# A change to a kernel

A Trainium2 kernel in raw Bass. Each change is traced through the code before it is run; then its result is given, and at the end why.

## The inputs

From the reference program:

~~~python
D_MODEL = 1024
BATCH = 1
SEQ = 256
DEPTH = 1
HEAD_DIM = 64
MOBA_HEADS = 8
MOBA_BLOCK = 256
MOBA_TOPK = 3
MOBA_Q_CHUNK = 16
SWA_Q_HEADS = 8
SWA_KV_HEADS = 2
SWA_WINDOW = 128
MEM_LEN = 256
XATTN_HEADS = 4
XATTN_HEAD_DIM = 128
N_GROUPS = 4
EXPERTS_PER_GROUP = 8
EXPERT_TOPK = 2
D_EXPERT = 256
RMS_EPS = 1e-6
NEG = -1e30
MOBA_WIDTH = MOBA_HEADS * HEAD_DIM
SWA_Q_WIDTH = SWA_Q_HEADS * HEAD_DIM
SWA_KV_WIDTH = SWA_KV_HEADS * HEAD_DIM
IN_SPLITS = (MOBA_WIDTH, MOBA_WIDTH, MOBA_WIDTH,
             SWA_Q_WIDTH, SWA_KV_WIDTH, SWA_KV_WIDTH,
             D_MODEL, D_MODEL)
IN_WIDTH = sum(IN_SPLITS)
kernel_name = "hybrid_moba_swa_gated_hiermoe"
_drawn_inputs = setup_inputs
def setup_inputs(seed: int = 0) -> dict:
    key = jax.random.key(seed)
    ks = jax.random.split(key, 24)
    L, D = DEPTH, D_MODEL
    f32 = jnp.float32
    nrm = lambda k, shape, fan_in: jax.random.normal(k, shape, f32) * (fan_in ** -0.5)
    gain = lambda k, shape: 1.0 + 0.02 * jax.random.normal(k, shape, f32)
    return {
        "x": jax.random.normal(ks[0], (BATCH, SEQ, D), f32),
        "mem": jax.random.normal(ks[1], (BATCH, MEM_LEN, D), f32),
        "mix_norm_g": gain(ks[2], (L, D)),
        "w_in": nrm(ks[3], (L, D, IN_WIDTH), D),
        "moba_out_w": nrm(ks[4], (L, MOBA_WIDTH, D), MOBA_WIDTH),
        "swa_out_w": nrm(ks[5], (L, SWA_Q_WIDTH, D), SWA_Q_WIDTH),
        "swa_sinks": 0.5 * jax.random.normal(ks[6], (L, SWA_Q_HEADS), f32),
        "mix_out_w": nrm(ks[7], (L, D, D), D),
        "xattn_norm_g": gain(ks[8], (L, D)),
        "mem_norm_g": gain(ks[9], (L, D)),
        "xattn_wq": nrm(ks[10], (L, D, XATTN_HEADS * XATTN_HEAD_DIM), D),
        "xattn_wkv": nrm(ks[11], (L, D, 2 * XATTN_HEADS * XATTN_HEAD_DIM), D),
        "xattn_wo": nrm(ks[12], (L, XATTN_HEADS * XATTN_HEAD_DIM, D), XATTN_HEADS * XATTN_HEAD_DIM),
        "ffn_norm_g": gain(ks[13], (L, D)),
        "router_group_w": nrm(ks[14], (L, D, N_GROUPS), D),
        "router_group_b": 0.01 * jax.random.normal(ks[15], (L, N_GROUPS), f32),
        "router_expert_w": nrm(ks[16], (L, D, N_GROUPS * EXPERTS_PER_GROUP), D),
        "router_expert_b": 0.01 * jax.random.normal(ks[17], (L, N_GROUPS * EXPERTS_PER_GROUP), f32),
        "expert_w_gate": nrm(ks[18], (L, N_GROUPS, EXPERTS_PER_GROUP, D, D_EXPERT), D),
        "expert_w_up": nrm(ks[19], (L, N_GROUPS, EXPERTS_PER_GROUP, D, D_EXPERT), D),
        "expert_w_down": nrm(ks[20], (L, N_GROUPS, EXPERTS_PER_GROUP, D_EXPERT, D), D_EXPERT),
        "final_norm_g": gain(ks[21], (D,)),
    }
def setup_inputs(seed=0):
    import zlib
    import numpy as np
    out = dict(_drawn_inputs(seed))
    spreads = {}
    factors = {'xattn_norm_g': 8.0,
     'mem_norm_g': 8.0,
     'router_group_b': 200.0,
     'router_expert_b': 42.488,
     'final_norm_g': 20.814,
     'ffn_norm_g': 8.0}
    for name, (base, spread) in spreads.items():
        noise = np.random.default_rng([zlib.crc32(name.encode()), seed]).standard_normal(out[name].shape)
        drawn = base * np.exp(spread * noise) if base else spread * noise
        out[name] = __import__('jax').numpy.asarray(drawn.astype(out[name].dtype))
    for name, factor in factors.items():
        out[name] = (out[name] * factor).astype(out[name].dtype)
    return out
~~~

## The kernel

This version passes the check below. Parts that the changes do not touch are left out, as marked.

~~~python
from contextlib import ExitStack
import concourse.bass as bass
from concourse import mybir
P = 128
def hybrid_layer(nc, x, mem, mix_norm_g, w_in, moba_out_w, swa_out_w, swa_sinks, mix_out_w, xattn_norm_g,
                 mem_norm_g, xattn_wq, xattn_wkv, xattn_wo, ffn_norm_g, router_group_w, router_group_b,
                 router_expert_w, router_expert_b, expert_w_gate, expert_w_up, expert_w_down,
                 final_norm_g, out):
    F32, F32R = mybir.dt.float32, mybir.dt.float32r
    I32, U32 = mybir.dt.int32, mybir.dt.uint32
    ALU, ACT, AX = mybir.AluOpType, mybir.ActivationFunctionType, mybir.AxisListType
    T, D = x.shape[1], x.shape[2]
    TT, KD = T // P, D // P
    HD, HEADS, WINDOW = 64, 8, 128
    PAIRS = HEADS // 2
    XH = 4
    XSCALE = float(P) ** -0.5
    NG, EPG = expert_w_gate.shape[1], expert_w_gate.shape[2]
    NE, FE = NG * EPG, expert_w_gate.shape[4]
    KF = FE // P
    WIN = 32
    QE = P // WIN
    QUADS = NE // QE
    ROUNDS = T // WIN
    EPS, NEG, BIG = 1e-6, -1e30, -3e38
    UNLISTED = 1000
    CW = 256
    HK = 4
    SK = T + WINDOW
# ... lines 30 to 36 left out
    def both_halves(w, col):
        return [w[:, h * HK:(h + 1) * HK, col:col + CW] for h in range(2)]
# ... lines 39 to 52 left out
    NC, NH = len(kinds), len(halves)
    at = {k: kinds.index(k) for k in kinds}
    last = {k: NC - 1 - kinds[::-1].index(k) for k in kinds}
    ON_DVE = {"merge": 1, "mix": 1, "xo": 2}
    def evac_count(c):
        if kinds[c] in ON_DVE:
            return sum(ON_DVE.get(k, 0) for k in kinds[:c + 1])
        return sum(k not in ON_DVE for k in kinds[:c + 1])
    NW, NS = 3, 3
    GU_CHUNKS, MOE_CHUNKS = KD, KD + KF * 2
    BODY_QUADS = 4
    BODIES, BODY_CHUNKS = QUADS // BODY_QUADS, BODY_QUADS * MOE_CHUNKS
    SLOTS = 22
    def slot_of_chunk(i):
        return i % SLOTS
    def loads_of_slot(s):
        return sum(slot_of_chunk(i) == s for i in range(BODY_CHUNKS))
    def landed(i, body):
        s = slot_of_chunk(i)
        nth = sum(slot_of_chunk(n) == s for n in range(i))
        return body * (32 * loads_of_slot(s)) + 32 * (nth + 1)
    def previous_user(i):
        users = [n for n in range(BODY_CHUNKS) if slot_of_chunk(n) == slot_of_chunk(i)]
        return users[users.index(i) - 1] if users.index(i) else users[-1] - BODY_CHUNKS
    RUN = 4
    KH = KD // RUN
# ... lines 79 to 82 left out
    with ctx:
        place = [(nc.sbuf_base + 63) // 64 * 64]
        def region(nbytes):
            place[0] += nbytes
            assert place[0] <= nc.sbuf_usable_end
            return place[0] - nbytes
        def sb(name, shape, dt, offset=None):
            n = 4
            for s in shape[1:]:
                n *= s
            offset = region((n + 31) // 32 * 32) if offset is None else offset
            return nc.alloc_sbuf_tensor_at(name, shape, dt, offset=offset)
        slot_at = [region(8192) for _ in range(11)]
        mem_raw = sb("mem_raw", [P, TT, D], F32, slot_at[8])
        mixT_hi = sb("mixT_hi", [P, 2 * PAIRS, T], F32R, slot_at[9])
        mixT_lo = sb("mixT_lo", [P, 2 * PAIRS, T], F32R, slot_at[10])
        w_at = region(NW * HK * CW * 4)
        w_raw = sb("w_raw", [P, NW, HK, CW], F32, w_at)
        w_hi = sb("w_hi", [P, NS, HK, CW], F32R)
        w_lo = sb("w_lo", [P, NS, HK, CW], F32R)
        xres = sb("xres", [P, TT, D], F32)
        xn_at = region(8192)
        xn = sb("xn", [P, TT, D], F32, xn_at)
        r1 = region(16384)
        hT_hi = sb("hT_hi", [P, KD, T], F32R, r1)
        hT_lo = sb("hT_lo", [P, KD, T], F32R, r1 + 8192)
        mgT_hi = sb("mgT_hi", [P, KD, T], F32R, r1)
        mgT_lo = sb("mgT_lo", [P, KD, T], F32R, r1 + 8192)
        h2T_hi = sb("h2T_hi", [P, KD, T], F32R, slot_at[9])
        h2T_lo = sb("h2T_lo", [P, KD, T], F32R, slot_at[10])
# ... lines 113 to 131 left out
        sc_at = region(6144 + 3072)
        scores = sb("scores", [P, 2, 2, SK], F32, sc_at)
        probT = sb("probT", [P, 2, SK], F32, sc_at + 6144)
        g_rows = sb("g_rows", [4 * KD, P], F32, sc_at)
        xprob = sb("xprob", [P, XH, TT, T], F32, sc_at)
        h3T = sb("h3T", [P, KD, T], F32, sc_at)
        ones_r = sb("ones_r", [P, P], F32R, sc_at + 8192)
        below_r = sb("below_r", [P, P], F32R, sc_at + 8192 + 512)
        slot_at += [xn_at, sc_at]
        slots = [sb(f"moe_slot{s}", [P, 2048], F32, a) for s, a in enumerate(slot_at)]
        assert len(slots) == SLOTS
        moe_x = sb("moe_x", [P, KD, P], F32, r1 + 8192)
        sel = sb("sel", [P, TT, QE, WIN], F32, r1 + 12288)
        sel_norm = sb("sel_norm", [P, TT, QE, WIN], F32, sc_at + 8192)
        selw = sb("selw", [P, TT, QE, WIN], F32, r1 + 13312)
        selwT = sb("selwT", [P, T], F32, r1 + 14336)
        silu_g = sb("silu_g", [P, FE], F32, r1 + 15360)
        hid = sb("hid", [P, FE], F32, r2 + 16384)
        hidT = sb("hidT", [P, KF, P], F32, r2 + 17408)
        fin_g = sb("fin_g", [P, D], F32, slot_at[10])
        rt = w_at
        def small(name, shape, dt=F32):
            nonlocal rt
            n = 4
            for s in shape[1:]:
                n *= s
            rt += (n + 31) // 32 * 32
            assert rt <= w_at + HK * CW * 4
            return nc.alloc_sbuf_tensor_at(name, shape, dt, offset=rt - (n + 31) // 32 * 32)
# ... lines 161 to 175 left out
        ident = sb("ident", [P, P], F32)
# ... lines 177 to 190 left out
        mean_sq = sb("mean_sq", [P, 4 + 1, TT, 2], F32)
        mean_eps, rnorm = (sb(n, [P, 4 + 1, TT], F32) for n in ("mean_eps", "rnorm"))
# ... lines 193 to 199 left out
        PJ, SC, PT, PO = ([ctx.enter_context(nc.psum_tensor(f"{n}{i}", [P, 512], F32)) for i in range(2)]
                          for n in ("proj", "score", "probt", "attno"))
        LOGIT, LISTED, COUNTS = SC[0], SC[1], SC[0]
        ACC = ((PO[0], PJ[1]), (PO[1], PT[1]))
        HID_T, SEL_T = PT[0][:, 0:KF * P], SC[1][:, 0:T]
        NT_BANKS = (PT[0], PT[1], SC[0], SC[1])
        NT_BANKS3 = (SC[0], SC[1], PT[1], PO[1])
        def sem(name):
            return ctx.enter_context(nc.semaphore(name))
# ... lines 209 to 218 left out
        sq_done, ms_done, rs_done, xn_done, x0n_done = (
            sem(n) for n in ("sq_done", "ms_done", "rs_done", "xn_done", "x0n_done"))
# ... lines 221 to 230 left out
        h3_act, h3_dve, r_ew, r_weight, r_posm, r_slots, w_step, logits_ps = (
            sem(n) for n in ("h3_act", "h3_dve", "r_ew", "r_weight", "r_posm", "r_slots", "w_step", "logits_ps"))
        r_step, r_top, r_exp, r_mask, pos_ps, trips_set = (
            sem(n) for n in ("r_step", "r_top", "r_exp", "r_mask", "pos_ps", "trips_set"))
        sel_made, gather_ps, moe_x_sb, selT_ps, selT_sb, chunk_used, silu_done, hid_done = (
            sem(n) for n in ("sel_made", "gather_ps", "moe_x_sb", "selT_ps", "selT_sb", "chunk_used",
                             "silu_done", "hid_done"))
        hidT_ps, hidT_sb, y_act, y_dve, y0_ps = (
            sem(n) for n in ("hidT_ps", "hidT_sb", "y_act", "y_dve", "y0_ps"))
        slots_moved = sem("slots_moved")
        back_ps = [[sem(f"back_ps{t}{half}") for half in range(2)] for t in range(TT)]
        fin_xg, fin_act, fin_dve, out_done = (sem(n) for n in ("fin_xg", "fin_act", "fin_dve", "out_done"))
        block = ctx.enter_context(nc.Block())
        MEM_NORM, X2_NORM, X3_NORM = 1, 2, 3
        V1 = last["vx"]
        def sq_count(n, t):
            return 2 * n + t + 1 if n in (0, MEM_NORM) else 4 + 4 * (n - X2_NORM) + 3 + t
        STEPS = HEADS + 3
        FIRST_UNDER = 6
        XS_BANKS = (SC[0], SC[1], PO[0], PO[1])
        UNITS = 2 * PAIRS
        def s_max_count(j):
            return 2 * min(j + 1, PAIRS) + 4 * max(j + 1 - PAIRS, 0)
        def s_exp_count(j):
            return 4 * min(j + 1, PAIRS) + 5 * max(j + 1 - PAIRS, 0)
        @block.sync
        def _(sp):
            for t in range(TT):
                sp.dma_start(xres[:, t], x[0, t * P:(t + 1) * P, :]).then_inc(x_in[t], 16)
            for i, g in enumerate((mix_norm_g, mem_norm_g, xattn_norm_g, ffn_norm_g)):
                sp.dma_start(g_rows[i * KD:(i + 1) * KD, :], g[0].rearrange("(k p) -> k p", p=P)).then_inc(gain_in, 16)
            def load_half(g):
                if g >= NW:
                    sp.wait_ge(lo_done, g - NW + 1)
                sp.dma_start(w_raw[:, g % NW], halves[g]).then_inc(w_in_sem[g % NW], 16)
            def load_experts(i, body):
                q, c = divmod(i, MOE_CHUNKS)
                s, e0 = slot_of_chunk(i), (body * BODY_QUADS + q) * QE
                if c < GU_CHUNKS:
                    kh, e = divmod(c, QE)
                    dst = slots[s][:].rearrange("p (j n) -> p j n", j=2)
                    sp.dma_start(dst[:, 0:1], wg_v[kh, :, bass.ds(e0 + e, 1), :]).then_inc(moe_in[s], 16)
                    sp.dma_start(dst[:, 1:2], wu_v[kh, :, bass.ds(e0 + e, 1), :]).then_inc(moe_in[s], 16)
                else:
                    kt, pair = divmod(c - GU_CHUNKS, 2)
                    dst = slots[s][:].rearrange("p (e d) -> p e d", e=2)
                    for i in range(2):
                        sp.dma_start(dst[:, i:i + 1], wd_v[kt, :, bass.ds(e0 + 2 * pair + i, 1), :])\
                            .then_inc(moe_in[s], 16)
            for g in range(NW):
                load_half(g)
            sp.dma_start(gains_moe[:], ffn_norm_g[0].rearrange("(h p r) -> p h r", p=P, r=RUN)).then_inc(gm_in, 16)
            sp.dma_start(mem_raw[:], mem[0].rearrange("(t p) d -> p t d", p=P)).then_inc(mem_in, 16)
            sp.dma_start(wr[:, :, 0:NG], router_group_w[0].rearrange("(k p) n -> p k n", p=P)).then_inc(wr_in, 16)
# ... lines 285 to 309 left out
            load_experts(15, 0)
            sp.wait_ge(half_done, NH - 1)
            load_experts(16, 0)
            sp.wait_ge(half_done, NH)
            for i in range(17, 20):
                load_experts(i, 0)
            sp.wait_ge(sq_done, sq_count(X3_NORM, TT - 1))
            load_experts(20, 0)
            sp.wait_ge(logits_ps, 1)
            load_experts(21, 0)
            for i in range(SLOTS, BODY_CHUNKS):
                sp.wait_ge(chunk_used, previous_user(i) + 1)
                load_experts(i, 0)
            sp.wait_ge(trips_set, 1)
            total = sp.value_load(trips[0:1, 0:1], min_val=BODIES, max_val=BODIES * ROUNDS)
            with sp.Fori(1, total) as body:
                for i in range(BODY_CHUNKS):
                    sp.wait_ge(chunk_used, body * BODY_CHUNKS + previous_user(i) + 1)
                    load_experts(i, body % BODIES)
            sp.wait_ge(sel_made, total * (3 * BODY_QUADS))
            sp.dma_start(fin_g[:], final_norm_g.rearrange("(a n) -> a n", a=1).broadcast_to([P, D]))\
                .then_inc(fin_in, 16)
            for t in range(TT):
                for half, scaled in ((1, fin_dve), (0, fin_act)):
                    cols = slice(half * 512, (half + 1) * 512)
                    sp.wait_ge(scaled, t + 1)
                    sp.dma_start(out[0, t * P:(t + 1) * P, cols], xres[:, t, cols]).then_inc(out_done, 16)
            sp.wait_ge(out_done, 16 * 2 * TT)
        @block.gpsimd
        def _(pool):
            pool.memset(ident[:], 0.0).then_inc(c_misc, 1)
            pool.memset(mean_sq[:], 0.0)
            pool.memset(ones[:], 1.0).then_inc(c_ones, 1)
# ... lines 343 to 346 left out
            for kind in range(2):
                pool.iota(dist[:, kind, 0:P], [[1, P]], base=0, channel_multiplier=-1,
                          allow_small_or_imprecise_dtypes=True).then_inc(c_misc, 1)
                pool.iota(dist[:, kind, P:SK], [[1, T]], base=-P, channel_multiplier=-1,
                          allow_small_or_imprecise_dtypes=True).then_inc(c_misc, 1)
            pool.wait_ge(c_misc, 6)
            for kind in range(2):
# ... lines 354 to 360 left out
            pool.iota(iota_e[:], [[1, NE]], base=0, channel_multiplier=0,
                      allow_small_or_imprecise_dtypes=True).then_inc(c_misc, 1)
            pool.iota(iota_rw[:], [[WIN, ROUNDS]], base=UNLISTED, channel_multiplier=0,
                      allow_small_or_imprecise_dtypes=True).then_inc(c_misc, 1)
            pool.wait_ge(c_ones, 1)
            pool.affine_select(out=below[:], in_=ones[:], compare_op=ALU.is_gt, fill=0.0, base=0,
                               pattern=[[1, P]], channel_multiplier=-1).then_inc(c_misc, 1)
            def inverse_root(n):
                for t in range(TT):
                    pool.wait_ge(ms_done, 2 * n + t + 1)
                    pool.tensor_tensor(rnorm[:, n, t:t + 1], mean_eps[:, n, t:t + 1], mhalf[:, 0:1], ALU.pow)\
                        .then_inc(rs_done, 1)
# ... lines 373 to 396 left out
            def then(op):
                nonlocal written
                op.then_inc(w_step, 1)
                written += 1
                pool.wait_ge(w_step, written)
# ... lines 402 to 411 left out
        def _(act):
# ... lines 413 to 417 left out
            act.dma_start(br[:, NG:NG + NE], router_expert_b).then_inc(small_in, 16)
            def squares(n, src, t, half, junk=xn):
                cols = slice(half * 512, (half + 1) * 512)
                act.activation(junk[:, t, cols], src, ACT.Square, scale=float(D) ** -0.5,
                               accum_out=mean_sq[:, n, t, half:half + 1]).then_inc(sq_done, 1)
            def whole_squares(n, rows, t):
                act.activation(xn[:, t], rows[:, t], ACT.Square, scale=float(D) ** -0.5,
                               accum_out=mean_sq[:, n, t, 0:1]).then_inc(sq_done, 1)
            def row_squares(n, rows, t, half):
                squares(n, rows[:, t, half * 512:(half + 1) * 512], t, half)
            def unit_hi(n, hi, u):
                act.wait_ge(nt_ps, 4 * n + u + 1)
                for i in range(2):
                    k = 2 * u + i
                    op = act.activation(hi[:, k], NT_BANKS[u][:, i * T:(i + 1) * T], ACT.Copy,
                                        scale=gains[:, n, k:k + 1])
                op.then_inc(nt_hi, 1)
            def split_hi(g):
                if g >= NH:
                    return
                act.wait_ge(w_in_sem[g % NW], 16 * (g // NW + 1))
                if g >= NS:
                    act.wait_ge(half_done, g - NS + 1)
                act.activation(w_hi[:, g % NS], w_raw[:, g % NW], ACT.Copy).then_inc(hi_done, 1)
            def evacuate(c):
                k, i, src = kinds[c], kinds[:c].count(kinds[c]), PJ[c % 2]
# ... lines 444 to 469 left out
            def exponentials(j):
                b = j % 2
                act.wait_ge(s_max, s_max_count(j))
                for tt in range(TT):
                    cols = slice(0, P) if tt == 0 else slice(P, SK)
                    for hh in range(2):
                        i = 2 * tt + hh
                        act.activation(scores[:, b, hh, cols], scores[:, b, hh, cols], ACT.Exp,
                                       bias=nmax[:, b, tt, hh:hh + 1], accum_out=rsum[:, b, i:i + 1]).then_inc(s_exp, 1)
                if j >= PAIRS:
                    act.activation(sink_exp[:, b], sink_arg[:, b], ACT.Exp).then_inc(s_exp, 1)
            def prob_out(j):
                act.wait_ge(pt_ps, j + 1)
                if j:
                    act.wait_ge(pv_ps, j)
                for hh in range(2):
                    act.activation(probT[:, hh], PT[hh][:, 0:SK], ACT.Copy).then_inc(pt_sb, 1)
            def mix_out_hi(j):
                act.wait_ge(pv_ps, j + 1)
                act.activation(mixT_hi[:, j], PO[j % 2][:, 0:T], ACT.Copy).then_inc(mix_hi, 1)
# ... lines 490 to 520 left out
            def sigmoids(m):
                for g in (0, KD):
                    act.activation(gates[:, g + 2 * m:g + 2 * m + 2], gates[:, g + 2 * m:g + 2 * m + 2],
                                   ACT.Sigmoid).then_inc(sig_done, 1)
# ... lines 525 to 529 left out
            def merged_hi(m):
                act.wait_ge(mg_sum, m + 1)
                act.activation(mgT_hi[:, 2 * m:2 * m + 2], gates[:, 2 * m:2 * m + 2], ACT.Copy).then_inc(mg_hi, 1)
# ... lines 533 to 540 left out
            def step(c):
                split_hi(2 * c + 2)
                split_hi(2 * c + 3)
                if kinds[c] not in ON_DVE:
                    evacuate(c)
# ... lines 546 to 564 left out
            def xexponentials(h):
                act.wait_ge(xs_max, 2 * h + 2)
                for tt in range(TT):
                    act.activation(xprob[:, h, tt], XS_BANKS[h][:, tt * T:(tt + 1) * T], ACT.Exp,
                                   scale=xscale[:, tt:tt + 1], bias=xnmax[:, h, tt:tt + 1],
                                   accum_out=xsum[:, h, tt:tt + 1]).then_inc(xs_exp, 1)
            xexponentials(0)
            split_hi(2 * V1 + 2)
# ... lines 573 to 577 left out
            def ox_out_hi(h):
                act.wait_ge(xpv_ps, h + 1)
                act.activation(oxT_hi[:, h], PO[h % 2][:, 0:T], ACT.Copy).then_inc(ox_hi, 1)
            for h in range(XH):
                if h % 2 == 0:
                    act.wait_ge(xpt_ps, h + 1)
                    if h:
                        act.wait_ge(xpv_ps, h - 1)
                    act.activation(xpT[:, 0], PT[0][:], ACT.Copy).then_inc(xpt_act, 1)
                if h:
                    ox_out_hi(h - 1)
# ... lines 589 to 591 left out
            def h3_out(u):
                act.wait_ge(nt_ps, 4 * X3_NORM + u + 1)
                act.activation(h3T[:, 2 * u:2 * u + 2], NT_BANKS3[u][:].rearrange("p (k q) -> p k q", k=2),
                               ACT.Copy).then_inc(h3_act, 1)
            h3_out(0)
            act.wait_ge(ev_dve, evac_count(NC - 1) - 2)
            for t in range(TT):
                row_squares(X3_NORM, xres, t, 0)
            h3_out(2)
            act.wait_ge(ev_dve, evac_count(NC - 1))
            for t in range(TT):
                row_squares(X3_NORM, xres, t, 1)
            for t in range(TT):
                act.wait_ge(r_top, t + 1)
                act.activation(g_exp[:, t], g_log[:, t, 0:NG], ACT.Exp, bias=g_neg[:, t:t + 1],
                               accum_out=g_sum[:, t:t + 1]).then_inc(r_exp, 1)
            for t in range(TT):
                act.wait_ge(r_top, TT + t + 1)
                act.activation(e2[:, t:t + 1], e_top[:, t, 1:2], ACT.Exp, bias=e_neg[:, t:t + 1]).then_inc(r_exp, 1)
            act.wait_ge(trips_set, 1)
            total = act.value_load(trips[0:1, 0:1], min_val=BODIES, max_val=BODIES * ROUNDS)
            with act.Fori(0, total) as body:
                for q in range(BODY_QUADS):
# ... lines 615 to 619 left out
                        .then_inc(hidT_sb, 1)
                    act.wait_ge(y0_ps, n + 1)
                    act.activation(y_sb[:, 0:512], SC[0][:], ACT.Copy).then_inc(y_act, 1)
            for half in range(2):
                for t in range(TT):
                    act.wait_ge(back_ps[t][half], total * BODY_QUADS)
                    squares(4, ACC[t][half][:], t, half, xres)
            for t in range(TT):
                act.wait_ge(fin_xg, t + 1)
                act.wait_ge(rs_done, 2 * 4 + t + 1)
                act.activation(xres[:, t, 0:512], moe_x[:, 4 * t:4 * t + 4].rearrange("p k s -> p (k s)"), ACT.Copy,
                               scale=rnorm[:, 4, t:t + 1]).then_inc(fin_act, 1)
        @block.vector
        def _(dve):
            def means(n, t):
                dve.wait_ge(sq_done, sq_count(n, t))
                dve.tensor_scalar(mean_eps[:, n, t:t + 1], mean_sq[:, n, t, 0:1], mean_sq[:, n, t, 1:2], EPS,
                                  ALU.add, ALU.add).then_inc(ms_done, 1)
            def normalise(n, src, tiles=range(TT)):
                for t in range(TT):
                    means(n, t)
                for t in tiles:
                    dve.wait_ge(rs_done, 2 * n + t + 1)
                    dve.tensor_scalar(xn[:, t], src[:, t], rnorm[:, n, t:t + 1], None, ALU.mult).then_inc(xn_done, 1)
            def unit_lo(n, hi, lo, u):
                dve.wait_ge(nt_hi, 4 * n + u + 1)
                for i in range(2):
                    k = 2 * u + i
                    op = dve.scalar_tensor_tensor(out=lo[:, k], in0=NT_BANKS[u][:, i * T:(i + 1) * T],
                                                  scalar=gains[:, n, k:k + 1], in1=hi[:, k].bitcast(F32),
                                                  op0=ALU.mult, op1=ALU.subtract)
                op.then_inc(nt_lo, 1)
            def split_lo(g):
                if g >= NH:
                    return
                dve.wait_ge(hi_done, g + 1)
                dve.tensor_tensor(w_lo[:, g % NS], w_raw[:, g % NW], w_hi[:, g % NS].bitcast(F32), ALU.subtract)\
                    .then_inc(lo_done, 1)
# ... lines 658 to 682 left out
            def inverse_sums(j):
                b = j % 2
                dve.wait_ge(s_exp, s_exp_count(j))
                if j >= PAIRS:
                    dve.tensor_tensor(rsum[:, b], rsum[:, b], sink_exp[:, b], ALU.add).then_inc(c_sink, 1)
                    sunk[0] += 1
                    dve.wait_ge(c_sink, 1 + sunk[0])
                dve.reciprocal(rinv[:, b], rsum[:, b]).then_inc(s_inv, 1)
            def mix_out_lo(j):
                dve.wait_ge(mix_hi, j + 1)
                dve.tensor_tensor(mixT_lo[:, j], PO[j % 2][:, 0:T], mixT_hi[:, j].bitcast(F32), ALU.subtract)\
                    .then_inc(mix_lo, 1)
# ... lines 695 to 728 left out
            def merged_lo(m):
                dve.wait_ge(mg_hi, m + 1)
                dve.tensor_tensor(mgT_lo[:, 2 * m:2 * m + 2], gates[:, 2 * m:2 * m + 2],
                                  mgT_hi[:, 2 * m:2 * m + 2].bitcast(F32), ALU.subtract).then_inc(mg_lo, 1)
# ... lines 733 to 749 left out
            def add_residual(src, col):
                dst = xres[:, :, col:col + CW]
                dve.tensor_tensor(dst, dst, src[:].rearrange("p (t n) -> p t n", t=TT), ALU.add).then_inc(ev_dve, 1)
            def step(c):
                split_lo(2 * c + 2)
                split_lo(2 * c + 3)
# ... lines 756 to 774 left out
            def x_maxima(h):
                dve.wait_ge(xs_ps, h + 1)
                dve.tensor_reduce(xmax[:, h], XS_BANKS[h][:].rearrange("p (t m) -> p t m", t=TT), axis=AX.X,
                                  op=ALU.max).then_inc(xs_max, 1)
                dve.wait_ge(xs_max, 2 * h + 1)
                dve.scalar_tensor_tensor(out=xnmax[:, h], in0=xmax[:, h], scalar=-1.0, in1=xscale[:], op0=ALU.mult,
                                         op1=ALU.mult).then_inc(xs_max, 1)
            def x_inverse_sums(h):
                dve.wait_ge(xs_exp, 2 * h + 2)
                dve.reciprocal(xinv[:, h], xsum[:, h]).then_inc(xs_inv, 1)
# ... lines 785 to 794 left out
            def ox_out_lo(h):
                dve.wait_ge(ox_hi, h + 1)
                dve.tensor_tensor(oxT_lo[:, h], PO[h % 2][:, 0:T], oxT_hi[:, h].bitcast(F32), ALU.subtract)\
                    .then_inc(ox_lo, 1)
# ... lines 799 to 810 left out
            def h3_out(u):
                dve.wait_ge(nt_ps, 4 * X3_NORM + u + 1)
                dve.tensor_copy(h3T[:, 2 * u:2 * u + 2], NT_BANKS3[u][:].rearrange("p (k q) -> p k q", k=2))\
                    .then_inc(h3_dve, 1)
# ... lines 815 to 824 left out
            def mark(ts, op):
                op.then_inc(r_step, 1)
                steps[0] += 1
                for t in ts:
                    done[t] = steps[0]
            def after(ts):
                dve.wait_ge(r_step, max(done[t] for t in ts))
# ... lines 832 to 891 left out
            dve.wait_ge(r_posm, 1)
            dve.tensor_scalar(slot_of[:], posm[:], -float(UNLISTED), None, ALU.add).then_inc(r_slots, 1)
            after(both_tiles)
            mark(both_tiles, dve.tensor_scalar(over[:, 0:ROUNDS - 1], iota_rw[:, 1:ROUNDS], cmax[:], float(UNLISTED),
# ... lines 896 to 898 left out
            after(both_tiles)
            dve.tensor_scalar(trips[:], nover[:], float(BODIES), float(BODIES), ALU.mult, ALU.add).then_inc(trips_set, 1)
            dve.wait_ge(r_slots, 1)
            rnorm_bc = rnorm[:, X3_NORM].unsqueeze(2).unsqueeze(3).broadcast_to([P, TT, QE, WIN])
            iota_s = iota_e[:, 0:WIN].unsqueeze(1).unsqueeze(1).broadcast_to([P, TT, QE, WIN])
            dve.wait_ge(c_gain, 3)
            def one_hots(experts, made):
                dve.tensor_tensor(sel[:], slot_of[:, :, experts].unsqueeze(3).broadcast_to([P, TT, QE, WIN]),
                                  iota_s, ALU.is_equal).then_inc(sel_made, 1)
                dve.wait_ge(sel_made, made + 1)
                dve.tensor_tensor(sel_norm[:], sel[:], rnorm_bc, ALU.mult).then_inc(sel_made, 1)
            dve.wait_ge(gm_in, 16)
            one_hots(slice(0, QE), 0)
            dve.wait_ge(trips_set, 1)
            total = dve.value_load(trips[0:1, 0:1], min_val=BODIES, max_val=BODIES * ROUNDS)
            with dve.Fori(0, total) as body:
                for q in range(BODY_QUADS):
                    n = body * BODY_QUADS + q
                    experts = bass.ds((body % BODIES) * (BODY_QUADS * QE) + q * QE, QE)
                    for half in range(2):
                        dve.wait_ge(gather_ps, n * 2 + half + 1)
                        dve.tensor_tensor(moe_x[:, half * 4:half * 4 + 4],
                                          SC[half][:].rearrange("p (k s) -> p k s", k=4),
                                          gains_moe[:, half].unsqueeze(2)
                                          .broadcast_to([P, 4, P]), ALU.mult).then_inc(moe_x_sb, 1)
                    dve.wait_ge(r_weight, TT)
                    dve.tensor_tensor(selw[:], sel[:], wboth[:, :, experts].unsqueeze(3)
                                      .broadcast_to([P, TT, QE, WIN]), ALU.mult).then_inc(sel_made, 1)
                    dve.tensor_scalar(slot_of[:, :, experts], slot_of[:, :, experts], -float(WIN), None, ALU.add)\
                        .then_inc(slots_moved, 1)
                    dve.wait_ge(slots_moved, n + 1)
                    dve.wait_ge(silu_done, n + 1)
                    dve.tensor_tensor(hid[:], silu_g[:], PJ[0][:, FE:2 * FE], ALU.mult).then_inc(hid_done, 1)
                    dve.wait_ge(selT_ps, n + 1)
                    dve.tensor_copy(selwT[:], SEL_T).then_inc(selT_sb, 1)
                    next_body = (body + (q + 1) // BODY_QUADS) % BODIES
                    one_hots(bass.ds(next_body * (BODY_QUADS * QE) + (q + 1) % BODY_QUADS * QE, QE), n * 3 + 3)
                    dve.wait_ge(chunk_used, n * MOE_CHUNKS + MOE_CHUNKS)
                    dve.tensor_copy(y_sb[:, 512:], SC[1][:]).then_inc(y_dve, 1)
            dve.wait_ge(fin_in, 16)
            for t in range(TT):
                dve.wait_ge(sq_done, sq_count(X3_NORM, TT - 1) + t + 1)
                dve.tensor_tensor(moe_x[:, 4 * t:4 * t + 4].rearrange("p k s -> p (k s)"), ACC[t][0][:],
                                  fin_g[:, 0:512], ALU.mult).then_inc(fin_xg, 1)
            for t in range(TT):
                means(4, t)
            for t in range(TT):
                dve.wait_ge(rs_done, 2 * 4 + t + 1)
                dve.scalar_tensor_tensor(out=xres[:, t, 512:], in0=ACC[t][1][:], scalar=rnorm[:, 4, t:t + 1],
                                         in1=fin_g[:, 512:], op0=ALU.mult, op1=ALU.mult).then_inc(fin_dve, 1)
        @block.tensor
        def _(pe):
            def transpose_unit(banks, src, u, t):
                for i in range(2):
                    k = 2 * u + i
                    op = pe.transpose(banks[u][:, i * T + t * P:i * T + (t + 1) * P], src[:, t, k * P:(k + 1) * P],
                                      ident[:])
                return op
            def transpose_normalised(ready):
                for units in ((0, 1), (2, 3)):
                    for t in range(TT):
                        pe.wait_ge(*ready[t])
                        for u in units:
                            op = transpose_unit(NT_BANKS, xn, u, t)
                            if t == TT - 1:
                                op.then_inc(nt_ps, 1)
            def transpose_residual(banks, u, added_count):
                pe.wait_ge(ev_dve, added_count)
                for t in range(TT):
                    op = transpose_unit(banks, xres, u, t)
                op.then_inc(nt_ps, 1)
            def product(ps, a, b, start, stop):
                pe.matmul(ps, a[0], b[0], start=start, stop=False, skip_group_check=True)
                pe.matmul(ps, a[0], b[1], start=False, stop=False, skip_group_check=True)
                return pe.matmul(ps, a[1], b[0], start=False, stop=stop, skip_group_check=True)
            def half_chunk(g, hi, lo, ready=None, before=0, tiles=1):
# ... lines 975 to 978 left out
                if h == 0 and c >= 2:
                    pe.wait_ge(ev_dve if kinds[c - 2] in ON_DVE else ev_act, evac_count(c - 2))
                if g == 2 * at["merge"] + 1:
                    pe.wait_ge(nt_lo, 4 * MEM_NORM + 2)
# ... lines 983 to 985 left out
                for k in range(HK):
                    if ready is not None and k % tiles == 0:
                        pe.wait_ge(ready, before + (k0 + k) // tiles + 1)
                    for j in range(2):
                        W = (w_hi[:, b, k], w_lo[:, b, k])
                        wcol = [w[:, j * P:(j + 1) * P] for w in W]
                        X = (hi[:, k0 + k], lo[:, k0 + k])
# ... lines 993 to 1018 left out
            def pair_transposes(j):
                pe.wait_ge(s_norm, 4 * (j + 1))
                if j:
                    pe.wait_ge(pt_sb, 2 * j)
                for hh in range(2):
                    for i in range(3):
                        cols = slice(i * P, (i + 1) * P)
                        op = pe.transpose(PT[hh][:, cols], scores[:, j % 2, hh, cols], ident[:])
                op.then_inc(pt_ps, 1)
# ... lines 1028 to 1067 left out
            def chunk(c, hi, lo, *ready):
                half_chunk(2 * c, hi, lo, *ready)
                half_chunk(2 * c + 1, hi, lo, *ready)
# ... lines 1071 to 1083 left out
            def x_scores(h):
                pe.wait_ge(ev_act, evac_count((at["qx"], last["qx"])[h // 2]))
                for tt in range(TT):
                    op = pe.matmul(XS_BANKS[h][:, tt * T:(tt + 1) * T], qx[:, h, tt * P:(tt + 1) * P], kx[:, h],
                                   start=True, stop=True)
                op.then_inc(xs_ps, 1)
# ... lines 1090 to 1095 left out
            def x_transposes(h):
                pe.wait_ge(xs_norm, 2 * h + 2)
                for mt in range(2):
                    for tt in range(TT):
                        op = pe.transpose(PT[h % 2][:, mt * T + tt * P:mt * T + (tt + 1) * P],
                                          xprob[:, h, tt, mt * P:(mt + 1) * P], ident[:])
                op.then_inc(xpt_ps, 1)
            def x_values(h):
                pe.wait_ge((xpt_act, xpt_dve)[h % 2], h // 2 + 1)
                if h >= 2:
                    pe.wait_ge(ox_lo, h - 1)
                for mt in range(2):
                    op = pe.matmul(PO[h % 2][:, 0:T], vx[:, mt, h * P:(h + 1) * P], xpT[:, h % 2, mt * T:(mt + 1) * T],
                                   start=mt == 0, stop=mt == 1)
                op.then_inc(xpv_ps, 1)
# ... lines 1111 to 1117 left out
            X = 2 * at["xo"]
# ... lines 1119 to 1125 left out
            def logits(ks):
                for k in ks:
                    for t in range(TT):
                        op = pe.matmul(LOGIT[:, t * 64:t * 64 + NG + NE], h3T[:, k, t * P:(t + 1) * P], wrg[:, k],
                                       start=k == 0 and t == 0, stop=k == KD - 1, skip_group_check=True)
                return op
# ... lines 1132 to 1136 left out
            pe.wait_ge(h3_act, 2)
            logits((4, 5))
            pe.wait_ge(h3_dve, 2)
            logits((6, 7)).then_inc(logits_ps, 1)
            def copy_residual(half):
                for t in range(TT):
                    pe.matmul(ACC[t][half][:], ident[:], xres[:, t, half * 512:(half + 1) * 512], start=True,
                              stop=True)
            copy_residual(0)
            pe.wait_ge(c_misc, 17)
            pe.wait_ge(r_mask, 2)
            flat = both[:].rearrange("p t e -> p (t e)")
            pe.matmul(LISTED[:, 0:2 * NE], below_r[:], flat, start=True, stop=False, skip_group_check=True)
            pe.matmul(LISTED[:, NE:2 * NE], ones_r[:], both[:, 0], start=False, stop=True, skip_group_check=True)\
                .then_inc(pos_ps, 1)
            pe.matmul(COUNTS[:, 0:NE], ones_r[:], both[:, 0], start=True, stop=False)
            pe.matmul(COUNTS[:, 0:NE], ones_r[:], both[:, 1], start=False, stop=True).then_inc(pos_ps, 1)
            copy_residual(1)
            pe.wait_ge(trips_set, 1)
            total = pe.value_load(trips[0:1, 0:1], min_val=BODIES, max_val=BODIES * ROUNDS)
            with pe.Fori(0, total) as body:
                for q in range(BODY_QUADS):
                    n = body * BODY_QUADS + q
                    pe.wait_ge(sel_made, n * 3 + 2)
                    runs = xres[:].rearrange("p t (h q r) -> p t h r q", h=KH, r=RUN)
                    for k in range(KD):
                        for t in range(TT):
                            op = pe.matmul(SC[k // 4][:, (k % 4) * P:(k % 4 + 1) * P], runs[:, t, k // RUN, k % RUN],
                                           sel_norm[:, t].rearrange("p e s -> p (e s)"), start=t == 0, stop=t == TT - 1)
                        if k % 4 == 3:
                            op.then_inc(gather_ps, 1)
                    for k in range(KD):
                        kh, r = divmod(k, RUN)
                        if r == 0:
                            pe.wait_ge(moe_x_sb, n * 2 + kh + 1)
                            for e in range(QE):
                                i = q * MOE_CHUNKS + kh * QE + e
                                pe.wait_ge(moe_in[slot_of_chunk(i)], landed(i, body))
                        for e in range(QE):
                            s = slot_of_chunk(q * MOE_CHUNKS + kh * QE + e)
# ... lines 1177 to 1191 left out
                    def down_loaded(kt):
                        for pair in range(2):
                            i = q * MOE_CHUNKS + GU_CHUNKS + 2 * kt + pair
                            pe.wait_ge(moe_in[slot_of_chunk(i)], landed(i, body))
                    def down(half, kt):
                        for e in range(QE):
                            s = slot_of_chunk(q * MOE_CHUNKS + GU_CHUNKS + 2 * kt + e // 2)
                            col = (e % 2) * D + half * 512
                            op = pe.matmul(SC[half][e * WIN:(e + 1) * WIN, :], hidT[:, kt, e * WIN:(e + 1) * WIN],
                                           slots[s][:, col:col + 512], start=kt == 0, stop=kt == KF - 1)
                            if half == 1 and e % 2 == 1:
                                op.then_inc(chunk_used, 1)
                        return op
                    def back_to_tokens(t, half):
                        pe.matmul(ACC[t][half][:], selwT[:, t * P:(t + 1) * P],
                                  y_sb[:, half * 512:(half + 1) * 512], start=False, stop=True,
                                  skip_group_check=True).then_inc(back_ps[t][half], 1)
# ... lines 1209 to 1222 left out
_INS = ["x", "mem", "mix_norm_g", "w_in", "moba_out_w", "swa_out_w", "swa_sinks", "mix_out_w", "xattn_norm_g",
        "mem_norm_g", "xattn_wq", "xattn_wkv", "xattn_wo", "ffn_norm_g", "router_group_w", "router_group_b",
        "router_expert_w", "router_expert_b", "expert_w_gate", "expert_w_up", "expert_w_down", "final_norm_g"]
_OUTS = [((1, 256, 1024), "float32")]
def kernel(**inputs):
# ... lines 1228 to 1233 left out
    for name in _INS:
        a = _np.ascontiguousarray(inputs[name])
        arrays[f"in_{name}_dram"] = a
        args.append(nc.dram_tensor(f"in_{name}_dram", a.shape, _mybir.dt.from_np(a.dtype), kind="ExternalInput").ap())
    for i, (shape, dtype) in enumerate(_OUTS):
        dt = _mybir.dt.from_np(_np.dtype(dtype))
        args.append(nc.dram_tensor(f"out_{i}_dram", shape, dt, kind="ExternalOutput").ap())
# ... lines 1241 to 1245 left out
~~~

## The check

Each version is built for the chip and then run in the instruction-level simulator with its race detector on. The run must end, and the outputs must be finite and agree with the reference within bounds. A version can fail by a data race, a semaphore race, a deadlock, NaN or inf, wrong values, a read of memory that it has not written, or a refusal by the build. The simulator fills memory that was never written with NaN and refuses most reads of bytes that still belong to an earlier tile.

## Change 1, to the kernel above

~~~diff
--- before.py
+++ after.py
@@ -60,7 +60,7 @@
         return sum(k not in ON_DVE for k in kinds[:c + 1])
     NW, NS = 3, 3
     GU_CHUNKS, MOE_CHUNKS = KD, KD + KF * 2
-    BODY_QUADS = 4
+    BODY_QUADS = 8
     BODIES, BODY_CHUNKS = QUADS // BODY_QUADS, BODY_QUADS * MOE_CHUNKS
     SLOTS = 22
     def slot_of_chunk(i):
@@ -100,9 +100,11 @@
         w_raw = sb("w_raw", [P, NW, HK, CW], F32, w_at)
         w_hi = sb("w_hi", [P, NS, HK, CW], F32R)
         w_lo = sb("w_lo", [P, NS, HK, CW], F32R)
-        xres = sb("xres", [P, TT, D], F32)
+        xres_at = region(8192)
+        xres = sb("xres", [P, TT, D], F32, xres_at)
         xn_at = region(8192)
         xn = sb("xn", [P, TT, D], F32, xn_at)
+        xg = sb("xg", [P, TT, D], F32, xn_at)
         r1 = region(16384)
         hT_hi = sb("hT_hi", [P, KD, T], F32R, r1)
         hT_lo = sb("hT_lo", [P, KD, T], F32R, r1 + 8192)
@@ -137,13 +139,14 @@
         h3T = sb("h3T", [P, KD, T], F32, sc_at)
         ones_r = sb("ones_r", [P, P], F32R, sc_at + 8192)
         below_r = sb("below_r", [P, P], F32R, sc_at + 8192 + 512)
-        slot_at += [xn_at, sc_at]
+        slot_at += [sc_at, xres_at]
         slots = [sb(f"moe_slot{s}", [P, 2048], F32, a) for s, a in enumerate(slot_at)]
         assert len(slots) == SLOTS
         moe_x = sb("moe_x", [P, KD, P], F32, r1 + 8192)
         sel = sb("sel", [P, TT, QE, WIN], F32, r1 + 12288)
         sel_norm = sb("sel_norm", [P, TT, QE, WIN], F32, sc_at + 8192)
         selw = sb("selw", [P, TT, QE, WIN], F32, r1 + 13312)
+        junk3 = [sb(f"junk3{half}", [P, TT, 512], F32, r1 + (8192, 12288)[1 - half]) for half in range(2)]
         selwT = sb("selwT", [P, T], F32, r1 + 14336)
         silu_g = sb("silu_g", [P, FE], F32, r1 + 15360)
         hid = sb("hid", [P, FE], F32, r2 + 16384)
@@ -238,6 +241,7 @@
         hidT_ps, hidT_sb, y_act, y_dve, y0_ps = (
             sem(n) for n in ("hidT_ps", "hidT_sb", "y_act", "y_dve", "y0_ps"))
         slots_moved = sem("slots_moved")
+        xg_done, res_copied = sem("xg_done"), sem("res_copied")
         back_ps = [[sem(f"back_ps{t}{half}") for half in range(2)] for t in range(TT)]
         fin_xg, fin_act, fin_dve, out_done = (sem(n) for n in ("fin_xg", "fin_act", "fin_dve", "out_done"))
         block = ctx.enter_context(nc.Block())
@@ -313,9 +317,10 @@
             sp.wait_ge(half_done, NH)
             for i in range(17, 20):
                 load_experts(i, 0)
-            sp.wait_ge(sq_done, sq_count(X3_NORM, TT - 1))
+            sp.wait_ge(logits_ps, 1)
             load_experts(20, 0)
-            sp.wait_ge(logits_ps, 1)
+            sp.wait_ge(xg_done, 2 * TT)
+            sp.wait_ge(res_copied, 1)
             load_experts(21, 0)
             for i in range(SLOTS, BODY_CHUNKS):
                 sp.wait_ge(chunk_used, previous_user(i) + 1)
@@ -325,7 +330,7 @@
             with sp.Fori(1, total) as body:
                 for i in range(BODY_CHUNKS):
                     sp.wait_ge(chunk_used, body * BODY_CHUNKS + previous_user(i) + 1)
-                    load_experts(i, body % BODIES)
+                    load_experts(i, 0)
             sp.wait_ge(sel_made, total * (3 * BODY_QUADS))
             sp.dma_start(fin_g[:], final_norm_g.rearrange("(a n) -> a n", a=1).broadcast_to([P, D]))\
                 .then_inc(fin_in, 16)
@@ -333,7 +338,7 @@
                 for half, scaled in ((1, fin_dve), (0, fin_act)):
                     cols = slice(half * 512, (half + 1) * 512)
                     sp.wait_ge(scaled, t + 1)
-                    sp.dma_start(out[0, t * P:(t + 1) * P, cols], xres[:, t, cols]).then_inc(out_done, 16)
+                    sp.dma_start(out[0, t * P:(t + 1) * P, cols], xg[:, t, cols]).then_inc(out_done, 16)
             sp.wait_ge(out_done, 16 * 2 * TT)
         @block.gpsimd
         def _(pool):
@@ -424,7 +429,12 @@
                 act.activation(xn[:, t], rows[:, t], ACT.Square, scale=float(D) ** -0.5,
                                accum_out=mean_sq[:, n, t, 0:1]).then_inc(sq_done, 1)
             def row_squares(n, rows, t, half):
-                squares(n, rows[:, t, half * 512:(half + 1) * 512], t, half)
+                src = rows[:, t, half * 512:(half + 1) * 512]
+                if n == X3_NORM:
+                    act.activation(junk3[half][:, t], src, ACT.Square, scale=float(D) ** -0.5,
+                                   accum_out=mean_sq[:, n, t, half:half + 1]).then_inc(sq_done, 1)
+                else:
+                    squares(n, src, t, half)
             def unit_hi(n, hi, u):
                 act.wait_ge(nt_ps, 4 * n + u + 1)
                 for i in range(2):
@@ -601,6 +611,18 @@
             act.wait_ge(ev_dve, evac_count(NC - 1))
             for t in range(TT):
                 row_squares(X3_NORM, xres, t, 1)
+            act.wait_ge(sq_done, sq_count(X3_NORM, TT - 1))
+            for t in range(TT):
+                for h in range(2):
+                    half = slice(h * (D // 2), (h + 1) * (D // 2))
+                    if KH == 2:
+                        src = xres[:, t, half].rearrange("p (q r) -> p r q", r=RUN)
+                        dst = xg[:, t, half].rearrange("p (r q) -> p r q", r=RUN)
+                    else:
+                        runs = slice(h * (RUN // 2), (h + 1) * (RUN // 2))
+                        src = xres[:, t].rearrange("p (q r) -> p r q", r=RUN)[:, runs]
+                        dst = xg[:, t].rearrange("p (r q) -> p r q", r=RUN)[:, runs]
+                    act.activation(dst, src, ACT.Copy).then_inc(xg_done, 1)
             for t in range(TT):
                 act.wait_ge(r_top, t + 1)
                 act.activation(g_exp[:, t], g_log[:, t, 0:NG], ACT.Exp, bias=g_neg[:, t:t + 1],
@@ -623,11 +645,11 @@
             for half in range(2):
                 for t in range(TT):
                     act.wait_ge(back_ps[t][half], total * BODY_QUADS)
-                    squares(4, ACC[t][half][:], t, half, xres)
+                    squares(4, ACC[t][half][:], t, half, xg)
             for t in range(TT):
                 act.wait_ge(fin_xg, t + 1)
                 act.wait_ge(rs_done, 2 * 4 + t + 1)
-                act.activation(xres[:, t, 0:512], moe_x[:, 4 * t:4 * t + 4].rearrange("p k s -> p (k s)"), ACT.Copy,
+                act.activation(xg[:, t, 0:512], moe_x[:, 4 * t:4 * t + 4].rearrange("p k s -> p (k s)"), ACT.Copy,
                                scale=rnorm[:, 4, t:t + 1]).then_inc(fin_act, 1)
         @block.vector
         def _(dve):
@@ -914,7 +936,7 @@
             with dve.Fori(0, total) as body:
                 for q in range(BODY_QUADS):
                     n = body * BODY_QUADS + q
-                    experts = bass.ds((body % BODIES) * (BODY_QUADS * QE) + q * QE, QE)
+                    experts = slice(q * QE, (q + 1) * QE)
                     for half in range(2):
                         dve.wait_ge(gather_ps, n * 2 + half + 1)
                         dve.tensor_tensor(moe_x[:, half * 4:half * 4 + 4],
@@ -931,8 +953,8 @@
                     dve.tensor_tensor(hid[:], silu_g[:], PJ[0][:, FE:2 * FE], ALU.mult).then_inc(hid_done, 1)
                     dve.wait_ge(selT_ps, n + 1)
                     dve.tensor_copy(selwT[:], SEL_T).then_inc(selT_sb, 1)
-                    next_body = (body + (q + 1) // BODY_QUADS) % BODIES
-                    one_hots(bass.ds(next_body * (BODY_QUADS * QE) + (q + 1) % BODY_QUADS * QE, QE), n * 3 + 3)
+                    after = (q + 1) % BODY_QUADS * QE
+                    one_hots(slice(after, after + QE), n * 3 + 3)
                     dve.wait_ge(chunk_used, n * MOE_CHUNKS + MOE_CHUNKS)
                     dve.tensor_copy(y_sb[:, 512:], SC[1][:]).then_inc(y_dve, 1)
             dve.wait_ge(fin_in, 16)
@@ -944,7 +966,7 @@
                 means(4, t)
             for t in range(TT):
                 dve.wait_ge(rs_done, 2 * 4 + t + 1)
-                dve.scalar_tensor_tensor(out=xres[:, t, 512:], in0=ACC[t][1][:], scalar=rnorm[:, 4, t:t + 1],
+                dve.scalar_tensor_tensor(out=xg[:, t, 512:], in0=ACC[t][1][:], scalar=rnorm[:, 4, t:t + 1],
                                          in1=fin_g[:, 512:], op0=ALU.mult, op1=ALU.mult).then_inc(fin_dve, 1)
         @block.tensor
         def _(pe):
@@ -1140,9 +1162,11 @@
             logits((6, 7)).then_inc(logits_ps, 1)
             def copy_residual(half):
                 for t in range(TT):
-                    pe.matmul(ACC[t][half][:], ident[:], xres[:, t, half * 512:(half + 1) * 512], start=True,
-                              stop=True)
+                    op = pe.matmul(ACC[t][half][:], ident[:], xres[:, t, half * 512:(half + 1) * 512], start=True,
+                                   stop=True)
+                return op
             copy_residual(0)
+            copy_residual(1).then_inc(res_copied, 1)
             pe.wait_ge(c_misc, 17)
             pe.wait_ge(r_mask, 2)
             flat = both[:].rearrange("p t e -> p (t e)")
@@ -1151,17 +1175,16 @@
                 .then_inc(pos_ps, 1)
             pe.matmul(COUNTS[:, 0:NE], ones_r[:], both[:, 0], start=True, stop=False)
             pe.matmul(COUNTS[:, 0:NE], ones_r[:], both[:, 1], start=False, stop=True).then_inc(pos_ps, 1)
-            copy_residual(1)
+            pe.wait_ge(xg_done, 2 * TT)
             pe.wait_ge(trips_set, 1)
             total = pe.value_load(trips[0:1, 0:1], min_val=BODIES, max_val=BODIES * ROUNDS)
             with pe.Fori(0, total) as body:
                 for q in range(BODY_QUADS):
                     n = body * BODY_QUADS + q
                     pe.wait_ge(sel_made, n * 3 + 2)
-                    runs = xres[:].rearrange("p t (h q r) -> p t h r q", h=KH, r=RUN)
                     for k in range(KD):
                         for t in range(TT):
-                            op = pe.matmul(SC[k // 4][:, (k % 4) * P:(k % 4 + 1) * P], runs[:, t, k // RUN, k % RUN],
+                            op = pe.matmul(SC[k // 4][:, (k % 4) * P:(k % 4 + 1) * P], xg[:, t, k * P:(k + 1) * P],
                                            sel_norm[:, t].rearrange("p e s -> p (e s)"), start=t == 0, stop=t == TT - 1)
                         if k % 4 == 3:
                             op.then_inc(gather_ps, 1)
~~~

### Trace

1. The hunks in order.
 - `BODY_QUADS` goes from 4 to 8, which touches `BODIES`, `BODY_CHUNKS`, `landed` and `previous_user`.
 - `xres` gets a named address, and the new `xg` lies at `xn_at`.
 - The last two slots change from (`xn_at`, `sc_at`) to (`sc_at`, `xres_at`).
 - New `junk3[0]` is at r1+12288 and `junk3[1]` at r1+8192.
 - New semaphores are `xg_done` and `res_copied`.
 - SP: new waits before chunks 20 and 21, body index 0, and output from `xg`.
 - ACT: X3 squares write to `junk3`, four copies fill `xg`, and the final writes go to `xg`.
 - DVE: static expert slices, the name `after`, and the final write to `xg`.
 - PE: `copy_residual(1)` moves earlier, a wait on `xg_done` is added, and the gather reads `xg`.

2. Counts. NE=32 and QE=4 give QUADS=8, so BODIES=1. MOE_CHUNKS is 8+4=12, so BODY_CHUNKS is 96. 96 mod 22 is 8, so slots 0 to 7 take 5 loads a body and slots 8 to 21 take 4. For chunk 0 the users are 0, 22, 44, 66, 88, and `previous_user(0)` is -8. In body 1 the wait is 96-8+1=89, which means chunk 88 has been used. Chunk 7 waits for 96. Chunk 8 has last user 74 and waits for 75. Chunk 50, in the middle, waits for 28 used (29 plus 96·body). Chunk 95 waits on 73. Every load waits only on earlier chunks, so no cycle arises.

3. `landed`. Chunk 88 has nth=4, so body 0 waits for 160. Chunk 0 in body 1 waits for 160+32=192. Slot 21 holds chunks 21, 43, 65, 87, giving 128 and then 160. Could two fills of a slot mix in `moe_in[s]`? The second pair starts only after `chunk_used` passes the previous user, and PE had waited for the full 32 before using it. This closes.

4. Expert coverage. `load_experts(i, 0)` gives e0 = q·4, from 0 to 28, so the last index is 31. DVE uses `slice(q * QE, (q + 1) * QE)`. At q=7 the next one-hots use (8 mod 8)·4=0, and expert group 0 had 32 subtracted at q=0 of that body. `slots_moved` ≥ n+1 covers it. Trips become nover·1+1, between 1 and 8, matching one body per round. With total=1, `sp.Fori(1, total)` makes no trip; body 0 was loaded before it, so the counts still agree.

5. Does `after = (q + 1) % BODY_QUADS * QE` break the function `after(ts)`? All its printed calls precede the loop. After rebinding, only `one_hots` and `means` run, and neither calls it. Harmless.

6. The layout of `xg`. KD=8 and RUN=4 give KH=2, so the first branch is taken. `src` element (r, q) is column h·512+4q+r; `dst` is h·512+128r+q. The gather reads `xg[:, t, k * P:(k + 1) * P]`, with k=4h+r, which is h·512+128r+q. The old view `(h q r) -> p t h r q` gave h·512+4q+r for the same k. For k=5, q=127 both mean source column 512+508+1=1021. The operands are SBUF fp32 of shape [128,4,128] on ScalarE, which is legal.

7. Are the xn bytes free and `xg` filled before its first read? X2 squares already used all of xn as junk. The copies follow `act.wait_ge(sq_done, sq_count(X3_NORM, TT - 1))`, which is 4+4+3+1=12: 2+2+4+4 increments, hence every square is complete. Four copies raise `xg_done` to 4, and PE waits for `2 * TT`=4. No slot now lies on xn, so no load hits `xg`.

8. Slot 21 on `xres`. Its late readers are the X3 squares and `xg` copies on ACT, and the transposes and `copy_residual` on PE. SP waits for `xg_done` 4 and `res_copied` 1. The latter sits on the last of four matmuls, and the Trainium skill (TensorE: Matmul & The Clock Gate) states that MATMULs complete in program order, so half 0 is covered too. The final ACT and DVE writes moved to `xg`, so no printed line uses `xres` data later.

9. Slot 20 on `sc_at`. `h3T` is 8·256·4=8192 bytes, exactly the slot. `sp.wait_ge(logits_ps, 1)` follows the last logits matmul. `sel_norm` and `ones_r` start at +8192 and stay outside.

10. The earlier `copy_residual(1)` writes PJ[1] and PT[1]. PT[1] held unit 2 of `NT_BANKS3`, read by ACT `h3_out(2)`; PE waited `h3_act` 2. PJ[1] was read by the DVE residual adds; ACT's `evac_count(NC - 1)` wait covers them before `h3_out` of the squares' second half, but PE needs its own order. `transpose_residual` waits on `ev_dve` with an added count, and its last calls lie in left-out lines 1132-1136 or nearby. Transposing the last columns needs all additions, and `copy_residual(0)` already relied on such completeness. LISTED and COUNTS use SC[1] and SC[0], so the accumulators' written bits survive. The Trainium skill (PSUM) limits a clear to the bank and quadrants written.

11. `junk3` against its neighbours. Each is 2·512·4=4096 bytes. Half 1, at r1+8192, runs after all `ev_dve` counts and overlaps `moe_x`, which DVE writes only after `gather_ps`, itself after `xg_done`. Half 0, at r1+12288 to 16384, overlaps `sel`, `selw`, `selwT`, `silu_g`. DVE's `sel` comes after the router has used rnorm of X3, whose `means` wait for `sq_done` 11 and 12. That closes it.

12. Half 0 starts at `evac_count(NC - 1) - 2`, while the last xo chunk may still run. Does an xo operand such as `oxT_lo` lie in r1+12288? Its placement is in left-out lines 113-131, so this stays unseen. `mgT_lo` there is long consumed, since the residual after mix feeds cross-attention. No printed line shows a conflict.

13. The tail. fin_g goes to slot 10, last used by chunk 76 in quad 6. `sel_made` ≥ 24·total is met by the last quad's `selw`, after its gather, and PE order puts that behind chunk 76's matmuls. Final squares give `sq_done` 13 to 16; `means(4, t)` wait for 15 and 16, so DVE's write of `xg[:, t, 512:]` follows ACT's junk in the same bytes. ACT's first junk write waits `back_ps` = total·8, after PE's last gather read of `xg`. Output DMAs wait `fin_dve` and `fin_act`.

14. No fault was found. The riskiest new access is the load of chunk 21 over `xres`, closed by `sp.wait_ge(xg_done, 2 * TT)` with `sp.wait_ge(res_copied, 1)`. The remaining doubt is the first half of `junk3` over an unseen tensor. The forecast is a pass.

Verdict before the run: it passes the check (chance of passing: 82 in 100).

### Result

The version deadlocked.

~~~text
DeadlockException: Deadlock detected!
simulate(): machine quiescent with 7 timeline(s) still parked — deadlock:
  The program has branches, so an instruction said to be still to come may never run.
  Core 0: SP is stuck at I-724 (DMACopy, kernel.py:282): chunk_used (Sem200) is 96 and must be >= 97. Everything found on this core that adds to it has run; PE I-5573 (Matmult, kernel.py:1223) is the last in program order.
  Core 0: DVE is stuck at I-2582 (EventSemaphore, just before kernel.py:963): fin_in (Sem106) is 0 and must be >= 16. SP I-1096 (DMACopy, kernel.py:335) would add 16, but comes 224 instructions after I-724, where SP is stuck.
  Core 0: PE is stuck at I-5590 (EventSemaphore): barrier_Pool_Activation_PE_DVE_SP_release (Sem97) is 0 and must be >= 1. PL I-5597 (EventSemaphore) would add 4, but comes 5 instructions after I-1224, where PL is stuck.
  Core 0: ACT is stuck at I-1814 (EventSemaphore, just before kernel.py:652): fin_xg (Sem215) is 0 and must be >= 1. DVE I-2583 (TensorTensor, kernel.py:963) would add 1, but comes 1 instruction after I-2582, where DVE is stuck; 1 more instruction would add to it.
  Core 0: PL is stuck at I-1224 (TensorTensor, kernel.py:376): ms_done (Sem146) is 8 and must be >= 9. DVE I-2587 (TensorScalarPtr, kernel.py:658) would add 1, but comes 3 instructions after I-2582, where DVE is stuck; 1 more instruction would add to it.
~~~

## Trying a fix

SP waits for `chunk_used` 97 and has 96, PE's total for one round. So `total` is 1. In `sp.Fori(1, total)`, body 1, chunk 22 has previous user 0 and needs 96+0+1=97; chunks 0 to 21 need at most 96. SP therefore ran the body although `total` is 1, so step 4's zero trips is false. `BODY_QUADS = 8` set it off: formerly `total` was at least 2. The stuck `fin_in`, `fin_xg` and `ms_done` waits follow from SP. A repair can give SP's loop at least one rightful trip. Skipping it needs an unproven branch, and an extra round adds work. SP can instead load half rounds, with the slot pattern restarting every 48 chunks; the other engines keep whole rounds. Their loops start at 0.

~~~diff
--- before.py
+++ after.py
@@ -63,7 +63,9 @@
     BODY_QUADS = 8
     BODIES, BODY_CHUNKS = QUADS // BODY_QUADS, BODY_QUADS * MOE_CHUNKS
+    LOAD_QUADS = 4
+    LOADS, LOAD_CHUNKS = QUADS // LOAD_QUADS, LOAD_QUADS * MOE_CHUNKS
     SLOTS = 22
     def slot_of_chunk(i):
-        return i % SLOTS
+        return i % LOAD_CHUNKS % SLOTS
     def loads_of_slot(s):
         return sum(slot_of_chunk(i) == s for i in range(BODY_CHUNKS))
@@ -270,5 +272,5 @@
             def load_experts(i, body):
                 q, c = divmod(i, MOE_CHUNKS)
-                s, e0 = slot_of_chunk(i), (body * BODY_QUADS + q) * QE
+                s, e0 = slot_of_chunk(i), (body * LOAD_QUADS + q) * QE
                 if c < GU_CHUNKS:
                     kh, e = divmod(c, QE)
@@ -323,14 +325,14 @@
             sp.wait_ge(res_copied, 1)
             load_experts(21, 0)
-            for i in range(SLOTS, BODY_CHUNKS):
+            for i in range(SLOTS, LOAD_CHUNKS):
                 sp.wait_ge(chunk_used, previous_user(i) + 1)
                 load_experts(i, 0)
             sp.wait_ge(trips_set, 1)
-            total = sp.value_load(trips[0:1, 0:1], min_val=BODIES, max_val=BODIES * ROUNDS)
+            total = sp.value_load(over[0:1, 0:1].bitcast(I32), min_val=LOADS, max_val=LOADS * ROUNDS)
             with sp.Fori(1, total) as body:
-                for i in range(BODY_CHUNKS):
-                    sp.wait_ge(chunk_used, body * BODY_CHUNKS + previous_user(i) + 1)
-                    load_experts(i, 0)
-            sp.wait_ge(sel_made, total * (3 * BODY_QUADS))
+                for i in range(LOAD_CHUNKS):
+                    sp.wait_ge(chunk_used, body * LOAD_CHUNKS + previous_user(i) + 1)
+                    load_experts(i, body % LOADS)
+            sp.wait_ge(sel_made, total * (3 * LOAD_QUADS))
             sp.dma_start(fin_g[:], final_norm_g.rearrange("(a n) -> a n", a=1).broadcast_to([P, D]))\
                 .then_inc(fin_in, 16)
@@ -919,4 +921,7 @@
             after(both_tiles)
             mark(both_tiles, dve.tensor_reduce(nover[:], over[:, 0:ROUNDS - 1], axis=AX.X, op=ALU.add))
+            after(both_tiles)
+            mark(both_tiles, dve.tensor_scalar(over[:, 0:1].bitcast(I32), nover[:], float(LOADS), float(LOADS),
+                                               ALU.mult, ALU.add))
             after(both_tiles)
             dve.tensor_scalar(trips[:], nover[:], float(BODIES), float(BODIES), ALU.mult, ALU.add).then_inc(trips_set, 1)
~~~

For one round SP now has total 2: chunks 0 to 47 before the loop, 48 to 95 in one trip. Chunk 0 of that trip waits for 48-4+1=45, and slot 0 is next loaded after chunk 44. The largest wait is 48+25+1=74, below 96. `landed` follows the new slot map. The risk is `over`: its allocation is left out, and its first word is reused as an integer after the step wait. Faults past the deadlock may still be hidden. Chance of passing: 80 in 100.

The patched version passed the check.

The pass bears out the cause: once SP's loop has a second half round to load, the hang is gone. The patch cures the fault and keeps the static DVE slices and `xg`. It gives up SP's constant body index and some look-ahead: each half round after the first starts by reloading slots 0 to 3, which chunks 44 to 47 of the half round before used last. Reusing `over` guesses at left-out lines. No hunk was tested alone, and the patched version was not run on a chip.

## Why change 1 failed

The run decides the rule: a `Fori` whose start equals its end ran its body once. A loop tested only at its end is the likely mechanism; that is inferred.

Before the change `BODIES` was 2, so `min_val=BODIES` stayed above the loop's start of 1 and body 1 was always real work.

The Trainium skill (Debugging Trainium Hangs) lists unsatisfiable semaphore waits as a cause, so a chip taking the same extra trip would hang too (not run).

The trace in hindsight. Step 4 went wrong: "With total=1, `sp.Fori(1, total)` makes no trip". Zero-trip behaviour was assumed, and no printed line of the kernel supports it.

The printed code gave a warning. The change lowered `min_val=BODIES` to the loop's own start, and so allowed an empty range for the first time. Tracing the extra body against PE's total of uses would have shown the wait that cannot be met.

Step 2's conclusion, "Every load waits only on earlier chunks, so no cycle arises", is also too weak. Each load further needs PE to consume the earlier chunk, which happens only if PE runs that body. Step 13's `fin_g` argument likewise counts only PE's uses and leaves out SP's extra reload of slot 10. In the patched version that reload is gone.

In step 10, `h3_out(2)` stands before ACT's final `ev_dve` wait, so that wait does not cover it. Of the deciding counts, those of steps 3 and 7 hold.

To carry over. When a change lowers the minimum of a runtime loop bound or raises a loop's start, compare the minimum with the start of every loop using it. If they can be equal, do not assume the body is skipped: run one extra trip against the semaphore totals.
